# A change to a kernel

A Trainium2 kernel in raw Bass. Each change is traced through the code before it is run; then its result is given, and at the end why.

## The inputs

From the reference program:

~~~python
D_MODEL = 2048
BATCH = 1
SEQ = 512
DEPTH = 1
SB_HEADS = 8
SB_HEAD_DIM = 128
SB_WIDTH = SB_HEADS * SB_HEAD_DIM
SB_BLOCK = 128
HG_HEADS = 8
HG_KEY_DIM = 128
HG_VAL_DIM = 128
HG_K_WIDTH = HG_HEADS * HG_KEY_DIM
HG_V_WIDTH = HG_HEADS * HG_VAL_DIM
HG_CHUNK = 64
IN_COLS = 3 * SB_WIDTH + 2 * HG_K_WIDTH + 2 * HG_V_WIDTH + 2 * D_MODEL
D_FF = 5632
CONV_WIDTH = 3
EPS = 1e-6
kernel_name = "hybrid_stickbreaking_hgrn2_convffn"
_drawn_inputs = setup_inputs
def setup_inputs(seed: int = 0) -> dict:
    key = jax.random.key(seed)
    ks = jax.random.split(key, 16)
    f32 = jnp.float32
    nrm = lambda k, shape, s: jax.random.normal(k, shape, f32) * s
    return {
        "x": nrm(ks[0], (BATCH, SEQ, D_MODEL), 1.0),
        "g_mix": 1.0 + nrm(ks[1], (DEPTH, D_MODEL), 0.02),
        "w_in": nrm(ks[2], (DEPTH, D_MODEL, IN_COLS), D_MODEL ** -0.5),
        "g_q": 1.0 + nrm(ks[3], (DEPTH, SB_HEAD_DIM), 0.02),
        "g_k": 1.0 + nrm(ks[4], (DEPTH, SB_HEAD_DIM), 0.02),
        "lb_logits": nrm(ks[5], (DEPTH + 1, HG_K_WIDTH), 0.5),
        "g_hg_out": 1.0 + nrm(ks[6], (DEPTH, HG_VAL_DIM), 0.02),
        "p_a": nrm(ks[7], (DEPTH, SB_WIDTH, D_MODEL), SB_WIDTH ** -0.5),
        "p_b": nrm(ks[8], (DEPTH, HG_V_WIDTH, D_MODEL), HG_V_WIDTH ** -0.5),
        "w_o": nrm(ks[9], (DEPTH, D_MODEL, D_MODEL), D_MODEL ** -0.5),
        "g_ffn": 1.0 + nrm(ks[10], (DEPTH, D_MODEL), 0.02),
        "w_up": nrm(ks[11], (DEPTH, D_MODEL, 2 * D_FF), D_MODEL ** -0.5),
        "conv_w": nrm(ks[12], (DEPTH, CONV_WIDTH, 2 * D_FF), CONV_WIDTH ** -0.5),
        "conv_b": nrm(ks[13], (DEPTH, 2 * D_FF), 0.02),
        "w_down": nrm(ks[14], (DEPTH, D_FF, D_MODEL), D_FF ** -0.5),
    }
def setup_inputs(seed=0):
    import zlib
    import numpy as np
    out = dict(_drawn_inputs(seed))
    spreads = {}
    factors = {'g_mix': 4.102,
     'g_q': 28.393,
     'g_k': 26.674,
     'lb_logits': 2.908,
     'g_hg_out': 8.0,
     'g_ffn': 13.263,
     'conv_b': 13.085}
    for name, (base, spread) in spreads.items():
        noise = np.random.default_rng([zlib.crc32(name.encode()), seed]).standard_normal(out[name].shape)
        drawn = base * np.exp(spread * noise) if base else spread * noise
        out[name] = __import__('jax').numpy.asarray(drawn.astype(out[name].dtype))
    for name, factor in factors.items():
        out[name] = (out[name] * factor).astype(out[name].dtype)
    return out
~~~

## The kernel

This version passes the check below. Parts that the changes do not touch are left out, as marked.

~~~python
import numpy as np
import concourse.bass as bass
from concourse import mybir
F32 = mybir.dt.float32
F32R = mybir.dt.float32r
I32 = mybir.dt.int32
ALU = mybir.AluOpType
ACT = mybir.ActivationFunctionType
P = 128
SEQ = 512
DM = 2048
KT = DM // P
HEADS = 8
FF = 5632
FT = FF // P
EPS = 1e-6
SCALE = float(P) ** -0.5
MASKED = -(2.0 ** 100)
UK = 8
UC = UK * P
WSLOTS = 4
LEAD = 2
NB = SEQ // P
LEVELS = 7
HEAD_UNITS = 22
HEAD_TILES = 11
HEADS_PER_BODY = 2
# ... lines 28 to 31 left out
GROUP = 4
# ... lines 33 to 35 left out
HALF = SEQ // 2
KP = KT // 2
CYCLE = KP + GROUP
RING = 6
SC = 4 * P
WC = 7 * P
GROUPS_F = [[0, 1]] + [list(range(4 * g + 2, 4 * g + 6)) for g in range(10)] + [[FT - 2, FT - 1]]
STAGES, END_STAGES, END = 2, 8, 168
def feed_forward_slots():
    def whole(c, g):
        nonlocal d
        d += 1
        return (c, d - 1, GROUPS_F[g], True, True)
# ... lines 49 to 55 left out
    def pair(c):
        nonlocal d
        d += 2
        return [("down", [(c, d - 2, GROUPS_F[10], True, False)]),
                ("down", [(c, d - 2, GROUPS_F[11], False, True), (c + 1, d - 1, GROUPS_F[11], True, False)]),
                ("down", [(c + 1, d - 1, GROUPS_F[10], False, True)])]
# ... lines 62 to 64 left out
TABLE = feed_forward_slots()
SLOTS = len(TABLE)
LOOP0, BODY, LOOPS = 56, 96, 4
LOOP_END = LOOP0 + LOOPS * BODY
UPS = [sum(t[0] == "up" for t in TABLE[:n]) for n in range(SLOTS + 1)]
START_F = [TABLE.index(("up", f, 0)) for f in range(FT)]
assert SLOTS == 528 and TABLE[LOOP0] == ("up", 6, 0) and TABLE[LOOP_END] == ("up", 38, 0)
DOWNS = sorted((d, c) for t in TABLE if t[0] == "down" for c, d, _, _, last in t[1] if last)
# ... lines 73 to 76 left out
PRODUCTS = [(A11, B11, 0, 0), (S2, T2, 0, 1), (A12, B21, 1, 0), (S4, B22, 1, 1),
# ... lines 78 to 81 left out
ROW = [0, 512, 896, 1152, 1280]
P_MIX, P_FFN, P_CONV = 0, KT, 2 * KT
P_LB0 = P_CONV + 2 * FT * 4
P_LB1 = P_LB0 + HEADS
P_GQ = P_LB1 + HEADS
P_GK, P_GH = P_GQ + 1, P_GQ + 2
NPAR = P_GQ + 3
EXP_LN_SET, SIGMOID_SET = 6, 2
DVE_STEPS1, ACT_STEPS1 = 110, 18
class Steps:
    def __init__(self, eng, sem):
        self.eng, self.sem, self.base, self.n = eng, sem, 0, 0
    def did(self, ins):
        ins.then_inc(self.sem, 1)
        self.n += 1
    def wait(self, back=0):
        self.eng.wait_ge(self.sem, self.base + (self.n - back))
def build_program(nc, x_t, wstream, wslots, params, out_t):
    gates_dram = nc.dram_tensor("gates_scratch", (KT, 2, P, SEQ), F32, kind="Internal").ap()
    base = (nc.sbuf_base + 63) // 64 * 64
    T = SEQ * 4
    def sb(name, cols, at, dt=F32):
        return nc.alloc_sbuf_tensor_at(name, [P, cols], dt, offset=base + at)
# ... lines 105 to 121 left out
    NZ = ROW[4]
# ... lines 123 to 128 left out
    S = sb("S", NB * SEQ, at)
    cq = sb("cq", 6 * P, at + NB * T)
    kc = sb("kc", SEQ, at + NB * T + 4 * 6 * P)
    pre = sb("pre", SEQ, at + NB * T + 4 * 6 * P + T)
    suf = sb("suf", SEQ, at + NB * T + 4 * 6 * P + 2 * T)
    assert at + NB * T + 4 * 6 * P + 3 * T <= R4
# ... lines 135 to 143 left out
    hb = [sb(f"hb{j}", SEQ, tile[10 + j]) for j in range(2)]
    c0 = R4 + 12 * T
    ident = sb("ident", P, c0)
    ntri_r = sb("ntri_r", P, c0 + 4 * P, F32R)
    nones_r = sb("nones_r", P, c0 + 8 * P, F32R)
    ident_r = sb("ident_r", P, c0 + 12 * P, F32R)
    nmask_r = sb("nmask_r", P, c0 + 16 * P, F32R)
    ones_r = sb("ones_r", P, c0 + 20 * P, F32R)
    lmask = sb("lmask", LEVELS * 64, c0 + 24 * P)
    c1 = c0 + 24 * P + 4 * LEVELS * 64
    K = 1024
    ring_at = [0, 7 * K, 14 * K, 21 * K, R1 + 46 * K, R1 + 53 * K]
    w4_raw = [sb(f"w4_raw{j}", WC, a) for j, a in enumerate(ring_at)]
    w4_lo = [sb(f"w4_lo{j}", WC, a, F32R) for j, a in enumerate(ring_at)]
    w4_hi = [sb(f"w4_hi{j}", WC, a + 4 * WC, F32R) for j, a in enumerate(ring_at)]
    VC = 7 * HALF
    kp_at = [R2 + 8 * VC * j for j in range(4)] + [32 * K, R1, R1 + 32 * K, R1 + 14 * K]
    v_hi = [sb(f"v_hi{j}", VC, a, F32R) for j, a in enumerate(kp_at)]
    v_lo = [sb(f"v_lo{j}", VC, a + 4 * VC, F32R) for j, a in enumerate(kp_at)]
    assert 32 * K + 8 * VC + T <= R1 and kp_at[3] + 8 * VC + 4 * T <= R4 and R1 + 64 * K == R2
    vr_at = [R4 - 4 * T, R4 - 2 * T, tile[2]]
    v_raw = [sb(f"v_raw{j}", 2 * SEQ, a) for j, a in enumerate(vr_at)]
    t_raw = sb("t_raw", 4 * HALF, c0)
    assert c0 + 2 * T <= c1
    s_at = [R1 + 28 * K, R1 + 60 * K, R4 - 4 * T, R4 - 2 * T] + [R4 + 2 * T * j for j in range(4)]
    s_hi = [sb(f"s_hi{j}", SEQ, a, F32R) for j, a in enumerate(s_at)]
    s_raw = [sb(f"s_raw{j}", SEQ, a + T) for j, a in enumerate(s_at)]
    s_lo = [sb(f"s_lo{j}", SEQ, a + T, F32R) for j, a in enumerate(s_at)]
    PAD = 2
    a_pad = [sb("a_gate", SEQ + PAD, tile[8]), sb("a_val", SEQ + PAD, tile[8] + T + 32)]
    y_gate, y_val = sb("y_gate", SEQ, tile[10] + 64), sb("y_val", SEQ, tile[11] + 64)
    stage = [sb(f"stage{j}", SEQ, c0 + 64 + T * j) for j in range(STAGES)]
    assert c0 + 64 + STAGES * T <= c1
    stage_end = [sb(f"stage_end{j}", SEQ, R2 + T * j) for j in range(END_STAGES)]
    u_sum, v_sum, g_sum = sb("u_sum", HALF, 28 * K), sb("v_sum", HALF, 29 * K), sb("g_sum", SEQ, 30 * K)
    r_tok4 = sb("r_tok4", SEQ, 46 * K)
    c0 = c1
    ones = sb("ones", P, c0)
    c0 += 4 * P
    par = sb("par", NPAR, c0)
    c0 = (c0 + 4 * NPAR + 31) // 32 * 32
    lb = sb("lb", 4 * HEADS, c0)
    c0 += 16 * HEADS
    gq_s = sb("gq_s", 1, c0)
    wait_cell = sb("wait_cell", 1, c0 + 32)
    c0 += 64
    assert base + c0 <= nc.sbuf_usable_end
    ntri, nones, nmask = (sb(n, P, tile[j]) for j, n in enumerate(("ntri", "nones", "nmask")))
    bank = [nc.alloc_psum_tensor(f"bank{j}", [P, SEQ], F32) for j in range(8)]
    Z = bank[2:6]
    misc_a, misc_b = bank[6], bank[7]
    BANKS2, BANKS3 = [2, 3, 4, 5], [6, 7]
    sem = nc.alloc_semaphore
    w_in_slot = [sem(f"w_in_slot{j}") for j in range(WSLOTS)]
    w_hi_ready, w_ready = sem("w_hi_ready"), sem("w_ready")
    unit_done = sem("unit_done")
    tile_out = sem("tile_out")
    par_in = sem("par_in")
    x_arrived = [sem(f"x_arrived{j}") for j in range(8)]
    const_step, const_ready = sem("const_step"), sem("const_ready")
    u_hi_ready, u_ready, x_sq_ready = sem("u_hi_ready"), sem("u_ready"), sem("x_sq_ready")
    sumsq_ready, rms_sum, rms_ms, rms_rs, rms_step = (
        sem(n) for n in ("sumsq_ready", "rms_sum", "rms_ms", "rms_rs", "rms_step"))
    lb_exp, lb_max = sem("lb_exp"), sem("lb_max")
    sq_hi_ready, sq_ready, ssq_done, ms_ready, rs_ready = (
        sem("sq_hi_ready"), sem("sq_ready"), sem("ssq_done"), sem("ms_ready"), sem("rs_ready"))
    qk_ready, vt_done, vt_ready = sem("qk_ready"), sem("vt_done"), sem("vt_ready")
    z_done, log1p_ready, sp_ready = sem("z_done"), sem("log1p_ready"), sem("sp_ready")
    sp_hi_ready, sp_lo_ready, c_done, prob_ready = (
        sem("sp_hi_ready"), sem("sp_lo_ready"), sem("c_done"), sem("prob_ready"))
    mix_done, sig_ready, silu_done = sem("mix_done"), sem("sig_ready"), sem("silu_done")
    xl_ready, lev_done, sel_ready, cross_ready = (
        sem("xl_ready"), sem("lev_done"), sem("sel_ready"), sem("cross_ready"))
    yb_ready = sem("yb_ready")
    gate_stored = [sem(f"gate_stored{j}") for j in range(2)]
    y_hi_ready, y_ready = sem("y_hi_ready"), sem("y_ready")
    gate_in = [sem(f"gate_in{j}") for j in range(2)]
    gate_sig, m_raw_ready, m_hi_ready, m_ready = (
        sem("gate_sig"), sem("m_raw_ready"), sem("m_hi_ready"), sem("m_ready"))
    xr_in = [sem(f"xr_in{j}") for j in range(2)]
    h_stored = [sem(f"h_stored{j}") for j in range(2)]
    h_sq_ready, v_raw_ready, t_step, t_ready, v_hi_ready, v_ready = (
        sem("h_sq_ready"), sem("v_raw_ready"), sem("t_step"), sem("t_ready"), sem("v_hi_ready"), sem("v_ready"))
    w4_in = [sem(f"w4_in{j}") for j in range(RING)]
    w4_step, w4_sums, w4_hi_ready, w4_ready, slot_done = (
        sem("w4_step"), sem("w4_sums"), sem("w4_hi_ready"), sem("w4_ready"), sem("slot_done"))
    p1_ready, up_out, first_out, a_ready, dve4_step = (
        sem("p1_ready"), sem("up_out"), sem("first_out"), sem("a_ready"), sem("dve4_step"))
# ... lines 232 to 238 left out
    def cols(t, j, n=SEQ):
        return t[:, bass.ds(j * n, n)] if not isinstance(j, int) else t[:, j * n:(j + 1) * n]
    def col(t, j):
        return t[:, bass.ds(j, 1)] if not isinstance(j, int) else t[:, j:j + 1]
    def place(n):
        if isinstance(n, int):
            return n, n % RING, n // RING + 1
        i, c = n
        at_ = LOOP0 + c
        return i * BODY + at_, at_ % RING, i * (BODY // RING) + (at_ // RING + 1)
    def entry(n):
        return TABLE[n] if isinstance(n, int) else TABLE[LOOP0 + n[1]]
    def later(n, k):
        return n + k if isinstance(n, int) else (n[0], n[1] + k)
    def is_up(n):
        return entry(n)[0] == "up"
    def exists(n):
        return not isinstance(n, int) or n < SLOTS
    def ups_before(n):
        return UPS[n] if isinstance(n, int) else n[0] * (UPS[LOOP0 + BODY] - UPS[LOOP0]) + UPS[LOOP0 + n[1]]
    def group_of(n, f):
        return f if isinstance(n, int) else n[0] * 8 + f
    def stage_of(d):
        if d < END:
            return stage[d % STAGES], added[d % STAGES], 16 * (d // STAGES + 1)
        j = (d - END) % END_STAGES
        return stage_end[j], added[STAGES + j], 16 * ((d - END) // END_STAGES + 1)
    def down_of(n, d):
        return d if isinstance(n, int) else n[0] * 32 + d
    def diagonal(m):
        a = S[:, 0:1]
        if m == 0:
            return bass.AP(tensor=a.tensor, offset=a.offset, ap=[list(a.ap[0]), [SEQ + P, NB], [1, P]])
        return bass.AP(tensor=a.tensor, offset=a.offset + m,
                       ap=[list(a.ap[0]), [SEQ + P, NB], [2 * m, 64 // m], [1, m]])
    def halves(t, m, c=SEQ):
        return t[:, 0:c].rearrange("p (g two r) -> p g two r", two=2, r=m)
    LEVEL_AT = {0: (0, 0), 1: (0, 256), 2: (1, 0), 3: (1, 256), 4: (0, 0), 5: (0, 256), 6: (1, 0)}
    ROUND = [(0, 1, 2, 3), (4, 5, 6)]
    with nc.Block() as block:
        @block.sync
        def _(sp_):
            def load_unit(n, slot):
                sp_.dma_start(w_raw[slot][:, :], wstream[n, :, :]
                              if isinstance(n, int) else wstream[bass.ds(n, 1), :, :]
                              .rearrange("o p c -> (o p) c")).then_inc(w_in_slot[slot], 16)
            def load_slot(n, ring):
                sp_.dma_start(w4_raw[ring][:, 0:SC], wslots[n, :, :]
                              if isinstance(n, int) else wslots[bass.ds(n, 1), :, :]
                              .rearrange("o p c -> (o p) c")).then_inc(w4_in[ring], 16)
            XC = KT * SEQ // 8
            sp_.dma_start(par[:, :], params).then_inc(par_in, 16)
            load_unit(0, 0)
            for e in range(8):
                sp_.dma_start(x_in[:, e * XC:(e + 1) * XC], x_t[:, e * XC:(e + 1) * XC]).then_inc(x_arrived[e], 16)
                if e in (2, 5, 7):
                    load_unit({2: 1, 5: 2, 7: 3}[e], {2: 1, 5: 2, 7: 3}[e])
            with sp_.Fori(1, START4 // WSLOTS) as r:
                for slot in range(WSLOTS):
                    sp_.wait_ge(unit_done, r * WSLOTS + (slot + 1))
                    load_unit(r * WSLOTS + slot, slot)
            for n in range(RING):
                sp_.wait_ge(unit_done, WSLOTS + START4 - WSLOTS + min(n, WSLOTS - 1) + 1)
                load_slot(n, n)
            with sp_.Fori(0, SLOTS // RING - 1) as r:
                for ring in range(RING):
                    sp_.wait_ge(slot_done, r * RING + (ring + 1))
                    load_slot(r * RING + (RING + ring), ring)
        @block.gpsimd
        def _(pool):
            n = 0
            def step(ins):
                nonlocal n
                ins.then_inc(const_step, 1)
                n += 1
                pool.wait_ge(const_step, n)
            step(pool.memset(ones[:, :], 1.0))
            step(pool.memset(nones[:, :], -1.0))
            step(pool.memset(nmask[:, :], MASKED))
            step(pool.affine_select(out=ident[:, :], in_=ones[:, :], compare_op=ALU.is_equal, fill=0.0,
                                    base=0, pattern=[[-1, P]], channel_multiplier=1))
            step(pool.affine_select(out=ntri[:, :], in_=nones[:, :], compare_op=ALU.is_ge, fill=0.0,
                                    base=0, pattern=[[-1, P]], channel_multiplier=1))
            step(pool.affine_select(out=nmask[:, :], in_=nmask[:, :], compare_op=ALU.is_ge, fill=0.0,
                                    base=0, pattern=[[-1, P]], channel_multiplier=1))
            for L in range(LEVELS):
                m, g = 1 << L, 64 >> L
                mv = lmask[:, L * 64:(L + 1) * 64].rearrange("p (j r) -> p j r", j=g)
                ov = ones[:, 0:64].rearrange("p (j r) -> p j r", j=g)
                step(pool.affine_select(out=mv, in_=ov, compare_op=ALU.is_ge, fill=0.0,
                                        base=0, pattern=[[-2 * m, g], [0, m]], channel_multiplier=1))
                step(pool.affine_select(out=mv, in_=mv, compare_op=ALU.is_ge, fill=0.0,
                                        base=m - 1, pattern=[[2 * m, g], [0, m]], channel_multiplier=-1))
            pool.sem_inc(const_ready, 1)
            with pool.Fori(0, HEADS) as h:
                for k in range(4):
                    j, which = k % 2, k // 2
                    pool.wait_ge(tile_out, h * HEAD_TILES + (2 + 7 + k + 1))
                    pool.dma_start(gates_dram[bass.ds(h * 2 + j, 1), which, :, :].rearrange("o p c -> (o p) c"),
# ... lines 338 to 340 left out
            def load_gates(c, j):
                src = gates_dram[c, :, :, :] if isinstance(c, int) else \
                    gates_dram[bass.ds(c, 1), :, :, :].rearrange("o a p c -> (o a) p c")
                pool.dma_start(g_in[j][:, :].rearrange("p (a c) -> p a c", a=2),
                               src.rearrange("a p c -> p a c")).then_inc(gate_in[j], 16)
# ... lines 346 to 355 left out
                for j in range(2):
                    pool.wait_ge(tile_out, r * 2 + (2 + TILES3 + j + 1))
                    pool.dma_start(cols(out_t, r * 2 + j), hb[j][:, :]).then_inc(h_stored[j], 16)
                    pool.dma_start(xr[j][:, :], cols(x_t, r * 2 + (j + 2))).then_inc(xr_in[j], 16)
            for j in range(2):
                c = KT - 2 + j
                pool.wait_ge(tile_out, 2 + TILES3 + c + 1)
                pool.dma_start(cols(out_t, c), hb[j][:, :]).then_inc(h_stored[j], 16)
            for j in range(2):
                pool.wait_ge(h_stored[j], 16 * KT // 2)
            pool.sem_inc(stage_free, STAGES)
            seen = 0
            for d, c in DOWNS:
                buf, done, _ = stage_of(d)
                pool.wait_ge(down_out, GROUP + d + 1)
                pool.dma_start(out_t[:, c * SEQ:(c + 1) * SEQ], buf[:, :], accum_op=ALU.add).then_inc(done, 16)
                while seen < (d if d < END else d - END_STAGES + 2):
                    _, done, value = stage_of(seen)
                    pool.wait_ge(done, value)
                    pool.sem_inc(stage_free, 1)
                    seen += 1
            for d in range(seen, len(DOWNS)):
                _, done, value = stage_of(d)
                pool.wait_ge(done, value)
        @block.scalar
        def _(act):
            steps = Steps(act, act_step)
            def split_hi(n, slot, arrived):
                act.wait_ge(w_in_slot[slot], arrived)
                act.wait_ge(unit_done, n + 1)
                act.activation(w_hi[slot][:, :], w_raw[slot][:, :], ACT.Copy).then_inc(w_hi_ready, 1)
            def split_ahead(start, i, body, p):
                q = p + LEAD
                if isinstance(i, int):
                    n = start + i * body + q
                    if WSLOTS <= n < START4:
                        split_hi(n, n % WSLOTS, 16 * (n // WSLOTS + 1))
                else:
                    assert start % WSLOTS == 0 and body % WSLOTS == 0
                    split_hi(i * body + (start + q), q % WSLOTS,
                             i * (16 * body // WSLOTS) + 16 * ((start + q) // WSLOTS + 1))
            act.wait_ge(par_in, 16)
            XC = KT * SEQ // 4
            def squares(c):
                act.activation(x_sq[:, c * XC:(c + 1) * XC], x_in[:, c * XC:(c + 1) * XC],
                               ACT.Square).then_inc(x_sq_ready, 1)
            split_hi(0, 0, 16)
            for k in range(KT):
                if k % 2 == 0:
                    act.wait_ge(x_arrived[k // 2], 16)
                act.activation(cols(u_hi, k), cols(x_in, k), ACT.Copy,
                               scale=col(par, P_MIX + k)).then_inc(u_hi_ready, 1)
                if k == 5:
                    split_hi(1, 1, 16)
            split_hi(2, 2, 16)
            squares(0)
            squares(1)
            split_hi(3, 3, 16)
            squares(2)
            squares(3)
            act.wait_ge(lb_max, 2)
            act.activation(lb[:, 0:2 * HEADS], lb[:, 2 * HEADS:4 * HEADS], ACT.Exp).then_inc(lb_exp, 1)
            def load_tables(table_set):
                act.add_instruction(mybir.InstLoadActFuncSet(name=nc.get_next_instruction_name(),
                                                             act_func_set_id=table_set, engine=act.engine))
            def inv_sqrt_start(ready, value, done):
                act.wait_ge(ready, value)
                steps.did(act.activation(rs[:, :], ms[:, :], ACT.Ln))
                steps.wait()
                act.activation(rs[:, :], rs[:, :], ACT.Exp, scale=-0.5).then_inc(done, 1)
            def squares_of(x, hi):
                steps.did(act.activation(sq[:, :], x, ACT.Square))
                steps.wait()
                act.activation(hi[:, :], sq[:, :], ACT.Copy).then_inc(sq_hi_ready, 1)
            def phase1_body(i):
                for hh in range(HEADS_PER_BODY):
                    def per(a, b):
                        return i * (HEADS_PER_BODY * a) + (hh * a + b)
                    def tile_ready(t):
                        act.wait_ge(tile_out, per(HEAD_TILES, 2 + t + 1))
                    late = int(isinstance(i, int) and hh == 0)
                    for p in range(HEAD_UNITS):
                        split_ahead(0, i, BODY1, hh * HEAD_UNITS + p)
                        if p == 0:
                            load_tables(EXP_LN_SET)
# ... lines 441 to 454 left out
                        if late and p == 9:
                            act.wait_ge(vt_done, per(2, 1))
                            act.activation(v_tok[:, :], misc_b[:, :], ACT.Copy).then_inc(vt_ready, 1)
                        if p == 6 + 3 * late:
                            act.wait_ge(z_done, per(1, 1))
# ... lines 460 to 466 left out
                        if p == 7 + 3 * late:
                            act.wait_ge(sp_ready, per(1, 1))
                            act.activation(sp_hi[:, :], sp[:, :], ACT.Copy).then_inc(sp_hi_ready, 1)
                        if p == 8 and not late:
                            act.wait_ge(vt_done, per(2, 1))
                            act.activation(v_tok[:, :], misc_b[:, :], ACT.Copy).then_inc(vt_ready, 1)
                        if p == 9 + 3 * late:
                            act.wait_ge(c_done, per(1, 1))
# ... lines 475 to 477 left out
                            tile_ready(3)
                            act.activation(pre[:, :], pre[:, :], ACT.Sigmoid).then_inc(sig_ready, 1)
                            tile_ready(4)
                            act.activation(rs[:, :], qn[:, :], ACT.Sigmoid).then_inc(sig_ready, 1)
                        if p == 10 + 3 * late:
                            act.wait_ge(mix_done, per(2, 1))
                            act.activation(cols(y_raw, per(1, 0)), misc_a[:, :], ACT.Copy).then_inc(act_step, 1)
                            steps.n += 1
                        if p == 12 + late:
                            act.wait_ge(vt_done, per(2, 2))
                            act.activation(v_tok[:, :], misc_b[:, :], ACT.Copy).then_inc(vt_ready, 1)
                        if p == 13 + late:
                            tile_ready(6)
                            act.wait_ge(silu_done, per(2, 1))
                            act.activation(rs[:, :], og[:, :], ACT.Sigmoid).then_inc(sig_ready, 1)
                        if p == 15 + late:
                            act.wait_ge(lev_done, per(2, 2))
                            act.activation(S[:, P:SEQ], Z[2][:, 0:3 * P], ACT.Copy)
                            act.activation(S[:, SEQ + 2 * P:2 * SEQ], Z[3][:, 0:2 * P], ACT.Copy)
                            act.activation(S[:, 2 * SEQ + 3 * P:3 * SEQ], Z[3][:, 2 * P:3 * P],
                                           ACT.Copy).then_inc(cross_ready, 1)
                        if p == 17 + late:
                            act.wait_ge(mix_done, per(2, 2))
                            act.activation(cols(y_raw, per(1, HEADS)), misc_b[:, :], ACT.Copy)
                            squares_of(misc_b[:, :], sq_hi[1])
                        if p == 18 + late:
# ... lines 504 to 511 left out
            YC = GROUP * SEQ
            for c in range(4):
# ... lines 514 to 517 left out
                act.activation(y_hi[:, c * YC:(c + 1) * YC], y_raw[:, c * YC:(c + 1) * YC],
                               ACT.Copy).then_inc(y_hi_ready, 1)
            load_tables(SIGMOID_SET)
            with act.Fori(0, KT // 2) as i:
                for c in range(2):
                    for p in range(2):
# ... lines 524 to 527 left out
                        if p == 1:
                            act.wait_ge(m_raw_ready, i * 2 + (c + 1))
                            act.activation(cols(m_hi, i * 2 + c), cols(m_raw, i * 2 + c),
                                           ACT.Copy).then_inc(m_hi_ready, 1)
            def tile3(c):
                i = c // 2
                act.wait_ge(tile_out, 2 + TILES3 + c + 1)
                if c % 2 == 0 and i >= 3:
                    act.wait_ge(v_ready, i - 2)
                at_ = SEQ * (1 - c % 2)
                act.activation(v_raw[i % 3][:, at_:at_ + SEQ], hb[c % 2][:, :], ACT.Copy,
                               scale=col(par, P_FFN + c)).then_inc(v_raw_ready, 1)
                act.activation(sq[:, :], hb[c % 2][:, :], ACT.Square).then_inc(h_sq_ready, 1)
            def hi_kp(i):
                act.wait_ge(t_ready, i + 1)
                act.activation(v_hi[i][:, 0:3 * HALF], v_raw[i % 3][:, 0:3 * HALF], ACT.Copy)
                act.activation(v_hi[i][:, 3 * HALF:VC], t_raw[:, :], ACT.Copy).then_inc(v_hi_ready, 1)
            def hi_slot(n):
                if exists(n):
                    at_, ring, loads = place(n)
                    if is_up(n):
                        act.wait_ge(w4_sums, ups_before(n) + 1)
                    else:
                        act.wait_ge(w4_in[ring], loads * 16)
                    width = WC if is_up(n) else SC
                    act.activation(w4_hi[ring][:, 0:width], w4_raw[ring][:, 0:width], ACT.Copy).then_inc(w4_hi_ready, 1)
            for i in range(KP - 1):
                for p in range(4):
# ... lines 556 to 569 left out
            def p1_copy(n, f):
                act.wait_ge(slot_done, place(n)[0] - n_since(n, f))
                if f > 1:
                    act.wait_ge(first_out, 1)
                    act.wait_ge(up_out, group_of(n, f - 1))
                elif f > 0:
                    act.wait_ge(up_out, 1)
                b0 = 4 * (f == 1)
                act.activation(g_sum[:, 0:HALF], bank[b0][:, 0:HALF], ACT.Copy).then_inc(p1_ready, 1)
            def n_since(n, f):
                return (n if isinstance(n, int) else LOOP0 + n[1]) - (START_F[f] + KP)
            def conv_term(n, f, which):
                fn = group_of(n, f)
                act.wait_ge(a_ready, fn * 2 + (which + 1))
                if f > 0:
                    act.wait_ge(s_raw_ready, fn)
                at_ = fn * 4 + (P_CONV + 4 * FT * which)
                act.activation((y_gate, y_val)[which][:, :], a_pad[which][:, PAD:PAD + SEQ], ACT.Identity,
                               scale=col(par, at_ + 2), bias=col(par, at_ + 3)).then_inc(conv_start, 1)
            def silu(n, f):
                act.wait_ge(conv_ready, group_of(n, f + 1))
                act.activation(y_gate[:, :], y_gate[:, :], ACT.Silu).then_inc(silu_ready, 1)
            def s_high(n, f):
                act.wait_ge(s_raw_ready, group_of(n, f + 1))
                act.activation(s_hi[f % 8][:, :], s_raw[f % 8][:, :], ACT.Copy).then_inc(s_hi_ready, 1)
            def take_down(n, d, slots_done):
                act.wait_ge(slot_done, slots_done)
                if d < END:
                    act.wait_ge(stage_free, down_of(n, d + 1))
                elif d >= END + END_STAGES:
                    act.wait_ge(stage_free, STAGES + d - END_STAGES + 1)
                act.activation(stage_of(d)[0][:, :], bank[GROUP + d % GROUP][:, :], ACT.Copy).then_inc(down_out, 1)
            act.sem_inc(down_out, GROUP)
            def position(n):
# ... lines 604 to 678 left out
        def _(dve):
            steps = Steps(dve, dve_step)
            def split_lo(n, slot):
                dve.wait_ge(w_hi_ready, n + 1)
                dve.tensor_tensor(w_lo[slot][:, :], w_raw[slot][:, :], w_hi[slot][:, :].bitcast(F32),
                                  ALU.subtract).then_inc(w_ready, 1)
            def split_ahead(start, i, body, p):
                q = p + LEAD
                if isinstance(i, int):
                    n = start + i * body + q
                    if WSLOTS < n < START4:
                        split_lo(n, n % WSLOTS)
                else:
                    split_lo(i * body + (start + q), q % WSLOTS)
            dve.sem_inc(tile_out, 2)
            dve.wait_ge(par_in, 16)
            steps.did(dve.tensor_scalar(gq_s[:, :], col(par, P_GQ), SCALE, None, ALU.mult))
            steps.did(dve.tensor_tensor(lb[:, 0:HEADS], par[:, P_LB0:P_LB0 + HEADS],
                                        par[:, P_LB1:P_LB1 + HEADS], ALU.max))
            steps.wait()
            for j, at_ in enumerate((P_LB0, P_LB1)):
                dve.tensor_tensor(lb[:, (2 + j) * HEADS:(3 + j) * HEADS], par[:, at_:at_ + HEADS],
                                  lb[:, 0:HEADS], ALU.subtract).then_inc(lb_max, 1)
            XC = KT * SEQ // 4
            split_lo(0, 0)
            for k in range(KT):
                dve.wait_ge(u_hi_ready, k + 1)
                dve.scalar_tensor_tensor(out=cols(u_lo, k), in0=cols(x_in, k), scalar=col(par, P_MIX + k),
                                         in1=cols(u_hi, k).bitcast(F32), op0=ALU.mult,
                                         op1=ALU.subtract).then_inc(u_ready, 1)
                if k == 7:
                    split_lo(1, 1)
            split_lo(2, 2)
            dve.wait_ge(const_ready, 1)
            dve.tensor_copy(ident_r[:, :], ident[:, :])
            dve.tensor_copy(ntri_r[:, :], ntri[:, :])
            dve.tensor_copy(nones_r[:, :], nones[:, :])
            dve.tensor_copy(ones_r[:, :], ones[:, :])
            steps.did(dve.tensor_copy(nmask_r[:, :], nmask[:, :]))
            dve.wait_ge(x_sq_ready, 2)
            steps.did(dve.tensor_tensor(x_sq[:, 0:XC], x_sq[:, 0:XC], x_sq[:, XC:2 * XC], ALU.add))
            split_lo(3, 3)
            dve.wait_ge(x_sq_ready, 4)
            steps.did(dve.tensor_tensor(x_sq[:, 2 * XC:3 * XC], x_sq[:, 2 * XC:3 * XC],
                                        x_sq[:, 3 * XC:4 * XC], ALU.add))
            steps.wait()
            steps.did(dve.tensor_tensor(x_sq[:, 0:XC], x_sq[:, 0:XC], x_sq[:, 2 * XC:3 * XC], ALU.add))
            split_lo(4, 0)
            steps.wait()
            steps.did(dve.tensor_tensor(x_sq[:, 0:XC // 2], x_sq[:, 0:XC // 2], x_sq[:, XC // 2:XC], ALU.add))
            steps.wait()
            dve.tensor_tensor(sq[:, :], x_sq[:, 0:SEQ], x_sq[:, SEQ:2 * SEQ], ALU.add).then_inc(sumsq_ready, 1)
            dve.wait_ge(lb_exp, 1)
            steps.did(dve.tensor_tensor(lb[:, 2 * HEADS:3 * HEADS], lb[:, 0:HEADS], lb[:, HEADS:2 * HEADS], ALU.add))
            steps.wait()
            steps.did(dve.reciprocal(lb[:, 3 * HEADS:4 * HEADS], lb[:, 2 * HEADS:3 * HEADS]))
            steps.wait()
            steps.did(dve.tensor_tensor(lb[:, 0:HEADS], lb[:, 0:HEADS], lb[:, 3 * HEADS:4 * HEADS], ALU.mult))
            steps.wait()
            steps.did(dve.tensor_scalar(lb[:, HEADS:2 * HEADS], lb[:, 0:HEADS], -1.0, 1.0, ALU.mult, ALU.add))
            STEPS0 = steps.n
            def mean_square(psum, width, done):
                dve.tensor_scalar(ms[:, :], psum[:, :], 1.0 / width, EPS, ALU.mult, ALU.add).then_inc(done, 1)
            def newton(st, out):
                st.did(dve.tensor_tensor(tmp[:, :], rs[:, :], rs[:, :], ALU.mult))
                st.wait()
                st.did(dve.tensor_tensor(tmp[:, :], tmp[:, :], ms[:, :], ALU.mult))
                st.wait()
                st.did(dve.tensor_scalar(tmp[:, :], tmp[:, :], -0.5, 1.5, ALU.mult, ALU.add))
                st.wait()
                st.did(dve.tensor_tensor(out, tmp[:, :], rs[:, :], ALU.mult))
                st.wait()
            rms_steps = Steps(dve, rms_step)
            def token_mean(k, psum):
                dve.wait_ge(rms_sum, k)
                mean_square(psum, DM, rms_ms)
            def token_factor(k, out):
                dve.wait_ge(rms_rs, k)
                newton(rms_steps, out)
            def level(L):
                m = 1 << L
                X = halves(xl[:, L * SEQ:(L + 1) * SEQ], m)
                F_, G_ = halves(pre, m), halves(suf, m)
                Q, K = halves(qn, m), halves(kn, m)
                g = SEQ // (2 * m)
                if L == 0:
                    steps.did(dve.tensor_copy(G_[:, :, 0, :], F_[:, :, 1, :]))
                    steps.did(dve.tensor_copy(X[:, :, 0, :], K[:, :, 0, :]))
                else:
                    steps.did(dve.tensor_tensor(X[:, :, 0, :], K[:, :, 0, :], G_[:, :, 0, :], ALU.mult))
# ... lines 769 to 792 left out
            def last_gate(i, hh):
                def before(a):
                    return i * (HEADS_PER_BODY * a) + hh * a
                dve.wait_ge(gate_stored[1], before(32) - 16)
                dve.wait_ge(unit_done, before(HEAD_UNITS) + WSLOTS)
                dve.tensor_tensor(g_out[1][:, :], bank[(hh * HEAD_TILES - 1) % 2][:, :], r_tok[:, :],
                                  ALU.mult).then_inc(tile_out, 1)
            def phase1_body(i):
                for hh in range(HEADS_PER_BODY):
                    def per(a, b):
                        return i * (HEADS_PER_BODY * a) + (hh * a + b)
                    def take(t, out):
                        dve.wait_ge(unit_done, per(HEAD_UNITS, WSLOTS + 2 * t + 2))
                        b = t if late and t < 4 else (hh * HEAD_TILES + t) % 2
                        dve.tensor_tensor(out, bank[b][:, :], r_tok[:, :], ALU.mult).then_inc(tile_out, 1)
                    def normed(k, x, gain):
                        dve.wait_ge(rs_ready, per(3, k))
                        newton(steps, tmp[:, :])
                        return dve.scalar_tensor_tensor(out=x, in0=x, scalar=gain, in1=tmp[:, :],
                                                        op0=ALU.mult, op1=ALU.mult)
                    def squares_lo(k):
                        dve.wait_ge(sq_hi_ready, per(3, k))
                        dve.tensor_tensor(sq_lo[:, :], sq[:, :], sq_hi[k == 3][:, :].bitcast(F32),
                                          ALU.subtract).then_inc(sq_ready, 1)
                    def gate_out(t):
                        j = (t - 7) % 2
                        stores = per(32, 16 * ((t - 7) // 2))
                        if not isinstance(stores, int) or stores:
                            dve.wait_ge(gate_stored[j], stores)
                        take(t, g_out[j][:, :])
                    late = int(isinstance(i, int) and hh == 0)
                    for p in range(HEAD_UNITS):
                        split_ahead(0, i, BODY1, hh * HEAD_UNITS + p)
                        if p == 0 and not late:
                            last_gate(i, hh)
                        if late and p == 4:
                            token_mean(1, misc_b)
                        if late and p == 5:
                            token_factor(1, r_tok[:, :])
                        if p == (5 if late else 1):
                            take(0, qn[:, :])
                            if late:
                                take(1, kn[:, :])
                            squares_lo(1)
                            if late:
                                take(2, v_in[:, :])
                                take(3, pre[:, :])
                        if p == 3 and not late:
                            take(1, kn[:, :])
                            squares_lo(2)
                            normed(1, qn[:, :], gq_s[:, :]).then_inc(qk_ready, 1)
                        if p in ((6, 7, 19) if late else (2, 4, 18)):
                            k = {6: 1, 7: 2, 19: 3}[p] if late else {2: 1, 4: 2, 18: 3}[p]
                            if k == 2 and late:
                                squares_lo(2)
                                normed(1, qn[:, :], gq_s[:, :]).then_inc(qk_ready, 1)
                            dve.wait_ge(ssq_done, per(3, k))
                            mean_square(misc_a, P, ms_ready)
                        if p == (8 if late else 5):
                            normed(2, kn[:, :], col(par, P_GK)).then_inc(qk_ready, 1)
                            if not late:
                                take(2, v_in[:, :])
                        if p == 7 + 3 * late:
                            if not late:
                                take(3, pre[:, :])
                            dve.wait_ge(log1p_ready, per(1, 1))
                            for b in range(NB):
                                ins = dve.scalar_tensor_tensor(out=sp[:, ROW[b]:ROW[b + 1]], in0=Z[b][:, b * P:SEQ],
                                                               scalar=0.0, in1=za[:, ROW[b]:ROW[b + 1]],
                                                               op0=ALU.max, op1=ALU.add)
                            ins.then_inc(sp_ready, 1)
                        if p == 8 + 3 * late:
                            dve.wait_ge(sp_hi_ready, per(1, 1))
                            dve.tensor_tensor(sp_lo[:, :], sp[:, :], sp_hi[:, :].bitcast(F32),
                                              ALU.subtract).then_inc(sp_lo_ready, 1)
                        if p == 9 + 2 * late:
                            take(4, qn[:, :])
                            dve.memset(suf[:, :], 1.0)
                        if p == 10 + 2 * late:
                            dve.wait_ge(sig_ready, per(3, 1))
                            steps.did(dve.tensor_scalar(pre[:, :], pre[:, :], col(lb, per(1, HEADS)),
                                                        col(lb, per(1, 0)), ALU.mult, ALU.add))
                            dve.wait_ge(sig_ready, per(3, 2))
                            dve.tensor_tensor(qn[:, :], qn[:, :], rs[:, :], ALU.mult).then_inc(silu_done, 1)
                            steps.wait()
                            steps.did(dve.tensor_scalar(kn[:, :], pre[:, :], -1.0, 1.0, ALU.mult, ALU.add))
                            steps.wait()
                            dve.wait_ge(silu_done, per(2, 1))
                        if p == 11 + late:
                            take(5, v_in[:, :])
                            level(0)
                            level(1)
                        if p == 12 + late:
                            level(2)
                            level(3)
                            dve.sem_inc(xl_ready, 1)
                        if p == 13 + late:
                            take(6, og[:, :])
                            level(4)
                            level(5)
                        if p == 14 + late:
                            dve.wait_ge(lev_done, per(2, 1))
                            dve.wait_ge(mix_done, per(2, 1))
                            dve.wait_ge(sig_ready, per(3, 3))
                            dve.tensor_tensor(og[:, :], og[:, :], rs[:, :], ALU.mult).then_inc(silu_done, 1)
                            select(0)
                            level(6)
                            steps.did(dve.tensor_tensor(cq[:, 3 * P:4 * P], qn[:, 2 * P:3 * P], pre[:, 2 * P:3 * P], ALU.mult))
                            steps.did(dve.tensor_tensor(cq[:, 5 * P:6 * P], qn[:, 3 * P:4 * P], pre[:, 3 * P:4 * P], ALU.mult))
                            steps.did(dve.tensor_tensor(cq[:, 0:P], qn[:, P:2 * P], pre[:, P:2 * P], ALU.mult))
                            steps.did(dve.tensor_tensor(kc[:, 0:3 * P], kn[:, 0:3 * P], suf[:, 0:3 * P], ALU.mult))
                            steps.wait(2)
                            steps.did(dve.tensor_scalar(cq[:, 4 * P:5 * P], cq[:, 5 * P:6 * P],
                                                        pre[:, 3 * P - 1:3 * P], None, ALU.mult))
                            steps.did(dve.tensor_scalar(cq[:, P:2 * P], cq[:, 3 * P:4 * P],
                                                        pre[:, 2 * P - 1:2 * P], None, ALU.mult))
                            steps.wait()
                            dve.tensor_scalar(cq[:, 2 * P:3 * P], cq[:, 4 * P:5 * P],
                                              pre[:, 2 * P - 1:2 * P], None, ALU.mult).then_inc(xl_ready, 1)
                        if late and p == 16:
                            gate_out(7)
# ... lines 914 to 922 left out
                        if p == 19 + late:
                            yb = cols(y_raw, per(1, HEADS))
                            steps.did(normed(3, yb, col(par, P_GH)))
                            steps.wait()
                            dve.wait_ge(silu_done, per(2, 2))
# ... lines 928 to 936 left out
            YC = GROUP * SEQ
# ... lines 938 to 966 left out
            def tile3(c):
                j, i = c % 2, c // 2
                done = START3 + 2 * c + 2 if i < KP - 1 else START4 - 1 + j
                dve.wait_ge(xr_in[j], 16 * i + 16)
                if i > 0:
                    dve.wait_ge(h_stored[j], 16 * i)
                dve.wait_ge(unit_done, WSLOTS + done)
                dve.tensor_tensor(hb[j][:, :], bank[BANKS3[j]][:, :], xr[j][:, :], ALU.add).then_inc(tile_out, 1)
                dve.wait_ge(h_sq_ready, c + 1)
                steps.wait()
                steps.did(dve.tensor_tensor(og[:, :], og[:, :], sq[:, :], ALU.add))
            def part(t, j, n=1):
                return t[:, j * HALF:(j + n) * HALF]
# ... lines 980 to 990 left out
            def lo_kp(i):
                dve.wait_ge(v_hi_ready, i + 1)
                dve.tensor_tensor(part(v_lo[i], 0, 3), part(v_raw[i % 3], 0, 3), part(v_hi[i], 0, 3).bitcast(F32),
                                  ALU.subtract)
                dve.tensor_tensor(part(v_lo[i], 3, 4), t_raw[:, :], part(v_hi[i], 3, 4).bitcast(F32),
                                  ALU.subtract).then_inc(v_ready, 1)
            def blocks(t, j, n=1):
                return t[:, j * P:(j + n) * P]
# ... lines 999 to 1013 left out
            def lo_slot(n):
                if exists(n):
                    at_, ring, loads = place(n)
                    width = WC if is_up(n) else SC
                    dve.wait_ge(w4_hi_ready, at_ + 1)
                    dve.tensor_tensor(w4_lo[ring][:, 0:width], w4_raw[ring][:, 0:width],
                                      w4_hi[ring][:, 0:width].bitcast(F32), ALU.subtract).then_inc(w4_ready, 1)
# ... lines 1021 to 1051 left out
            def take_up(n, f):
                fn = group_of(n, f)
                b0 = 4 * (f == 1)
                dve.wait_ge(dve4_step, fn * DVE_STEPS4 + 2)
                dve.tensor_tensor(a_pad[1][:, PAD:PAD + SEQ].rearrange("p (a c) -> p a c", a=2),
                                  v_sum[:, :].unsqueeze(1).broadcast_to((P, 2, HALF)),
                                  bank[b0 + 2][:, :].rearrange("p (a c) -> p a c", a=2), ALU.add).then_inc(dve4_step, 1)
                dve.wait_ge(dve4_step, fn * DVE_STEPS4 + 3)
                dve.tensor_tensor(a_pad[0][:, PAD:PAD + SEQ], bank[b0 + 1][:, :], g_sum[:, :],
                                  ALU.add).then_inc(first_out if f == 1 else up_out, 1)
# ... lines 1062 to 1072 left out
            def conv_tap(n, f, which, tap):
# ... lines 1074 to 1080 left out
                ins = dve.scalar_tensor_tensor(out=y[:, :], in0=a_pad[which][:, PAD - 2 + tap:PAD - 2 + tap + SEQ],
                                               scalar=col(par, at_ + tap), in1=y[:, :], op0=ALU.mult, op1=ALU.add)
                if tap == 1:
                    ins.then_inc(dve4_step, 1)
# ... lines 1085 to 1088 left out
            def product(n, f):
                fn = group_of(n, f)
                dve.wait_ge(silu_ready, fn + 1)
                dve.wait_ge(dve4_step, fn * DVE_STEPS4 + 7)
                dve.tensor_tensor(s_raw[f % 8][:, :], y_gate[:, :], y_val[:, :],
                                  ALU.mult).then_inc(s_raw_ready, 1)
            def s_low(n, f):
                k = f % 8
                dve.wait_ge(s_hi_ready, group_of(n, f + 1))
                dve.tensor_tensor(s_lo[k][:, :], s_raw[k][:, :], s_hi[k][:, :].bitcast(F32),
                                  ALU.subtract).then_inc(s_ready, 1)
# ... lines 1100 to 1186 left out
            def three(out, slot, kk, hi, lo, first, last):
                wh = w_hi[slot][:, kk * P:(kk + 1) * P]
                wl = w_lo[slot][:, kk * P:(kk + 1) * P]
                nc.tensor.matmul(out, wh, hi, start=first, stop=False)
                nc.tensor.matmul(out, wh, lo, start=False, stop=False)
                return nc.tensor.matmul(out, wl, hi, start=False, stop=last)
            def unit(n, slot, b, hi, lo, k0, first, last, ready=None, step=None, halfway=None):
                pe.wait_ge(w_ready, n + 1)
                for kk in range(UK):
                    if ready is not None and kk % step == 0:
                        pe.wait_ge(ready, (k0 + kk) // step + 1)
                    ins = three(bank[b][:, :], slot, kk, cols(hi, k0 + kk), cols(lo, k0 + kk),
                                first and kk == 0, last and kk == UK - 1)
                    if halfway is not None and kk == UK // 2 - 1:
                        halfway()
                ins.then_inc(unit_done, 1)
            def sum_squares(out, x):
                return nc.tensor.matmul(out[:, :], ones[:, :], x, start=True, stop=True)
            def sum_split_squares(hi):
                nc.tensor.matmul(misc_a[:, :], ones_r[:, :], hi[:, :], start=True, stop=False)
                return nc.tensor.matmul(misc_a[:, :], ones_r[:, :], sq_lo[:, :], start=False, stop=True)
            def to_tokens():
                for b in range(NB):
                    ins = nc.tensor.transpose(misc_b[:, b * P:(b + 1) * P], v_in[:, b * P:(b + 1) * P], ident[:, :])
                ins.then_inc(vt_done, 1)
            def mix(out):
                for b in range(NB):
                    ins = nc.tensor.matmul(out[:, b * P:SEQ], v_tok[:, b * P:(b + 1) * P],
                                           S[:, b * SEQ + b * P:(b + 1) * SEQ], start=b == 0, stop=b == NB - 1,
                                           skip_group_check=True)
                ins.then_inc(mix_done, 1)
            def levels(rnd):
                for L in ROUND[rnd]:
                    m = 1 << L
                    zb, at_ = LEVEL_AT[L]
                    for b in range(NB):
                        blk = xl[:, L * SEQ + b * P:L * SEQ + (b + 1) * P]
                        right = halves(blk, m, P)[:, :, 1, :]
                        dst = Z[zb][:, at_ + b * 64:at_ + (b + 1) * 64].rearrange("p (j r) -> p j r", r=m)
                        ins = nc.tensor.matmul(dst, blk, right, start=True, stop=True)
                return ins
            def sum_x():
                pe.wait_ge(const_step, 1)
                pe.wait_ge(sumsq_ready, 1)
                sum_squares(misc_b, sq[:, :]).then_inc(rms_sum, 1)
            def phase1_body(i):
                for hh in range(HEADS_PER_BODY):
                    def per(a, b):
                        return i * (HEADS_PER_BODY * a) + (hh * a + b)
# ... lines 1236 to 1304 left out
            def unit3(i, p, c, half):
                if half == 0:
                    pe.wait_ge(tile_out, i * 2 + (TILES3 + c + 1))
                pe.wait_ge(m_ready, UK * (half + 1))
                unit(i * 4 + (START3 + p), p, BANKS3[c], m_hi, m_lo, UK * half, half == 0, half == 1)
# ... lines 1310 to 1349 left out
            def slot4(n):
                if is_up(n):
                    up_slot(n)
                else:
                    down_slot(n)
                if isinstance(n, int) and n == 3:
                    pe.wait_ge(tile_out, 2 + TILES3 + KT)
                    pe.wait_ge(sumsq_ready, 2)
                    sum_squares(bank[7], tmp[:, :]).then_inc(rms_sum, 1)
# ... lines 1359 to 1365 left out
def column_tiles(w):
    k, n = w.shape
    return w.reshape(k // UC, UK, P, n // P, P).transpose(3, 0, 2, 1, 4).reshape(n // P, k // UC, P, UC)
def weight_stream(w_in, p_a, p_b, w_o):
    s = np.empty((START4, P, UC), np.float32)
    wi = column_tiles(w_in)
    H = HEADS
# ... lines 1373 to 1394 left out
def channels(a):
    return a.reshape(-1, P).T
def kernel(x, g_mix, w_in, g_q, g_k, lb_logits, g_hg_out, p_a, p_b, w_o, g_ffn, w_up, conv_w, conv_b, w_down):
# ... lines 1398 to 1413 left out
    args = [nc.dram_tensor(n, a.shape, F32, kind="ExternalInput").ap() for n, a in arrays.items()]
    out = nc.dram_tensor("out_t", (P, KT * SEQ), F32, kind="ExternalOutput").ap()
# ... lines 1416 to 1419 left out
~~~

## The check

Each version is built for the chip and then run in the instruction-level simulator with its race detector on. The run must end, and the outputs must be finite and agree with the reference within bounds. A version can fail by a data race, a semaphore race, a deadlock, NaN or inf, wrong values, a read of memory that it has not written, or a refusal by the build. The simulator fills memory that was never written with NaN and refuses most reads of bytes that still belong to an earlier tile. The race detector takes semaphore waits and drains, with what follows from them, as order. Queue order serves between TensorE's matmuls and transposes, except in the row-tile case below; on another engine it does not order a compute instruction's write after an earlier compute instruction's read, whatever the distance. It also counts as data races, when nothing orders them, two engines on one PSUM bank and 32-partition quadrant, reads included; two matmuls from different row tiles of one tiling mode into one bank and quadrant; and two Pool instructions in which different Q7 cores both read or both write the same 16 partitions, the cores being counted from each operand's start partition. A wait on an engine's compute instruction covers its earlier compute instructions. Most reads of SBUF or PSUM bytes last written under another tensor's name are refused, padding included.

## Change 1, to the kernel above

~~~diff
--- before.py
+++ after.py
@@ -186,7 +186,8 @@
     c0 += 16 * HEADS
     gq_s = sb("gq_s", 1, c0)
     wait_cell = sb("wait_cell", 1, c0 + 32)
-    c0 += 64
+    first_cell = sb("first_cell", 1, c0 + 64)
+    c0 += 96
     assert base + c0 <= nc.sbuf_usable_end
     ntri, nones, nmask = (sb(n, P, tile[j]) for j, n in enumerate(("ntri", "nones", "nmask")))
     bank = [nc.alloc_psum_tensor(f"bank{j}", [P, SEQ], F32) for j in range(8)]
@@ -291,8 +292,10 @@
             load_unit(0, 0)
             for e in range(8):
                 sp_.dma_start(x_in[:, e * XC:(e + 1) * XC], x_t[:, e * XC:(e + 1) * XC]).then_inc(x_arrived[e], 16)
-                if e in (2, 5, 7):
-                    load_unit({2: 1, 5: 2, 7: 3}[e], {2: 1, 5: 2, 7: 3}[e])
+                if e == 2:
+                    load_unit(1, 1)
+            load_unit(2, 2)
+            load_unit(3, 3)
             with sp_.Fori(1, START4 // WSLOTS) as r:
                 for slot in range(WSLOTS):
                     sp_.wait_ge(unit_done, r * WSLOTS + (slot + 1))
@@ -395,6 +398,7 @@
                     split_hi(i * body + (start + q), q % WSLOTS,
                              i * (16 * body // WSLOTS) + 16 * ((start + q) // WSLOTS + 1))
             act.wait_ge(par_in, 16)
+            act.activation(first_cell[:, :], par[:, 0:1], ACT.Copy)
             XC = KT * SEQ // 4
             def squares(c):
                 act.activation(x_sq[:, c * XC:(c + 1) * XC], x_in[:, c * XC:(c + 1) * XC],
@@ -721,9 +725,9 @@
             dve.wait_ge(x_sq_ready, 4)
             steps.did(dve.tensor_tensor(x_sq[:, 2 * XC:3 * XC], x_sq[:, 2 * XC:3 * XC],
                                         x_sq[:, 3 * XC:4 * XC], ALU.add))
+            split_lo(4, 0)
             steps.wait()
             steps.did(dve.tensor_tensor(x_sq[:, 0:XC], x_sq[:, 0:XC], x_sq[:, 2 * XC:3 * XC], ALU.add))
-            split_lo(4, 0)
             steps.wait()
             steps.did(dve.tensor_tensor(x_sq[:, 0:XC // 2], x_sq[:, 0:XC // 2], x_sq[:, XC // 2:XC], ALU.add))
             steps.wait()
@@ -836,7 +840,6 @@
                             squares_lo(1)
                             if late:
                                 take(2, v_in[:, :])
-                                take(3, pre[:, :])
                         if p == 3 and not late:
                             take(1, kn[:, :])
                             squares_lo(2)
@@ -848,6 +851,8 @@
                                 normed(1, qn[:, :], gq_s[:, :]).then_inc(qk_ready, 1)
                             dve.wait_ge(ssq_done, per(3, k))
                             mean_square(misc_a, P, ms_ready)
+                        if late and p == 8:
+                            take(3, pre[:, :])
                         if p == (8 if late else 5):
                             normed(2, kn[:, :], col(par, P_GK)).then_inc(qk_ready, 1)
                             if not late:
@@ -865,7 +870,7 @@
                             dve.wait_ge(sp_hi_ready, per(1, 1))
                             dve.tensor_tensor(sp_lo[:, :], sp[:, :], sp_hi[:, :].bitcast(F32),
                                               ALU.subtract).then_inc(sp_lo_ready, 1)
-                        if p == 9 + 2 * late:
+                        if p == 9 + late:
                             take(4, qn[:, :])
                             dve.memset(suf[:, :], 1.0)
                         if p == 10 + 2 * late:
~~~

### Trace

1. Hunks, in order.
   - SBUF: `first_cell` [P,1] at c0+64, and `c0 += 96` where it was 64.
   - Sync queue: unit 1 still goes after x piece 2; units 2 and 3 go after piece 7. Touches `w_raw[2]`, `w_raw[3]`, `w_in_slot[2]`, `w_in_slot[3]`.
   - Scalar: a Copy of `par[:, 0:1]` into `first_cell` after `par_in`.
   - Vector: `split_lo(4, 0)` moves ahead of one `steps.wait()` and one x_sq add. Touches `w_lo[0]`, `w_ready`.
   - Vector, late head only: `take(3, pre)` moves from p==5 to p==8. Touches bank 3, `pre`, `tile_out`.
   - Vector: `take(4, qn)` and the memset of `suf` go from `9 + 2 * late` to `9 + late`, so late 11 becomes 10 and other heads stay at 9. Touches bank 0, `qn`, `suf`, `tile_out`.

2. Space. R1 is left out, but `r_tok4` ends at 48K and the assert wants R1 ≥ 48K. With R1=48K, R2=112K, and R4=176K from `kp_at[3] + 8*VC + 4*T <= R4`, the sum is: c0 = 180224+24576 = 204800; c1 = +3072+1792 = 209664; ones 210176; NPAR = 32+352+16+3 = 403, giving 211788, rounded 211808; lb 211936; old end 212000, new end 212032. If usable SBUF ends at 208 KiB = 212992, some 960 bytes remain less base. The exact R4 and base are not printed, so the total is an estimate; growth is 32 bytes.

3. `first_cell` spans c0+64 to c0+68, clear of `wait_cell` (c0+32 to c0+36) and `gq_s`. The Copy reads par column 0, landed by `act.wait_ge(par_in, 16)`. Both operands are fp32 SBUF [P,1], legal on ScalarE. Nobody reads the cell and no semaphore is raised, so `steps` and `act_step` stay as they were.

4. Loads. Could a missing early load block anything? Scalar takes unit 1 at k==5 (still issued after x piece 2), then all x pieces up to `x_arrived[7]`, then `split_hi(2, 2, 16)` and later `split_hi(3, 3, 16)`. The sync queue has no wait before loads 2 and 3, since the first is in the Fori. Each slot has its own semaphore reaching 16, and the Fori's loads 4.. come after on the same slots, gated by `unit_done`. Nothing in the reordered run waits.

5. `split_lo(4, 0)` waits `w_hi_ready` ≥ 5. ScalarE gives the fifth at late p=2: `split_hi(4, 0, 32)` after `unit_done` ≥ 5, and with the WSLOTS base that is unit 0 done, so `w_lo[0]` is free. Could that now hang because the x_sq add follows it? Before the change it already preceded the sum that raises `sumsq_ready`. The one add it jumps over raises only `dve_step`, through `steps.did`. No printed scalar or PE line waits for `dve_step`, and any PE wait on `sumsq_ready` stood behind this split before too. The following `steps.wait()` still waits for n including both partial adds, so the combine reads finished data. Step counts do not change.

6. `take(3)` at late p=8: b=3, wait `unit_done` ≥ 4+6+2 = 12, so units 0..7 are done. Is bank 3 still unread when the Z products overwrite it (`Z = bank[2:6]`, Z[1] is bank 3)? The PE body is left out, but Z needs normalised `kn`, whose signal is `normed(2, ...).then_inc(qk_ready, 1)`, at p==8 too. The new block is printed above it, so the read comes first, and a wait on `qk_ready` 2 covers the earlier vector instruction. A Z matmul issued without waiting for that signal would already have read unfinished `kn`.

7. Order of `tile_out`. Takes 0,1,2 give 3,4,5; take 3 gives 6 at p=8; take 4 gives 7. The sequence of tiles is kept, and `tile_ready(3)` (≥6) on ScalarE stands at late p=12. `pre` is next read by the Sigmoid there, after its write. Writing `pre` later than before leaves earlier readers of those bytes further behind.

8. Could the delayed 6 deadlock with PE? Before p=8 VectorE waits `ssq_done` 2 at p=7. Suppose PE waits `tile_out` ≥ 6 ahead of unit 10 (tile 5, bank 1). Unit 10 needs `w_ready` 11, raised by `split_lo(10)` at vector p=8, itself after the `ssq_done` 2 wait. So in the passing version ssq 2 already came before unit 10 and no loop forms there. For tile 4 (units 8 and 9, bank 0), the bank only needs take 0. The exact PE wait is left out; one of ≥6 placed before ssq 2 would hang, but no printed line shows it.

9. ScalarE between: `split_hi(10)` at p=8 needs `unit_done` 11, unit 6, which predates unit 7. ScalarE's late p==9 copies misc_b after `vt_done`, which needs `v_in` from take 2, still at p=5. Closed.

10. `take(4)` at late p=10 overwrites `qn`. Are the Z matmuls through with it? In the same p, above it, stands `dve.wait_ge(log1p_ready, per(1, 1))`. ScalarE waits `z_done` at p == 6+3 = 9; its log1p instructions are left out, but they read Z and so follow that wait. The chain z_done → log1p_ready → take(4) orders the PE reads before the write.

11. Vector's own accesses of `qn`. `normed(1)` reads and writes it at p=7; `normed(2)` runs `newton(steps, ...)` afterwards, whose `st.wait()` covers all earlier vector instructions. ScalarE's square of `qn` precedes `sq_hi_ready` 1, awaited in `squares_lo(1)`. The lost order through `sp_hi_ready` therefore protects nothing of `qn`.

12. `take(4)` waits `unit_done` 14, units 8 and 9. Now `sp_lo` (p=11) comes after it: could PE want `sp_lo_ready` before unit 9? In the old p=11, `split_ahead` ran first: `split_lo(13)` needs `w_hi_ready` 14, whose `split_hi(13)` waits `unit_done` 14. So unit 9 already had to finish before `sp_lo`. No new cycle.

13. `suf` memset at p=10. Its bytes follow `pre` in a region whose overlays are left out. Printed za, sp and Z are live beside `pre` in other heads. Readers of phase 0 data (x_in, x_sq) were closed by `x_sq_ready` 4 and the lb steps' waits. First use of `suf` is in `level(0)` at p=12, behind the p=12 steps wait, which covers the memset.

14. ScalarE at p=12 writes `rs` from `qn` after `tile_ready(4)`, ≥7. It stands after the `c_done` wait, so the earlier 7 does not let it start sooner; vector's last read of `rs`, `newton` for `kn`, precedes anyway. Bank 0's next units (tile 6) need take 4 alone.

15. Weighed: no fault appears. The riskiest access is the early overwrite of `qn`, closed by `dve.wait_ge(log1p_ready, per(1, 1))`; next is bank 3, closed by the order of `take(3)` before the `qk_ready` increment. Residual risk lies in the unseen PE waits on `tile_out` and in hidden overlays. The forecast is that the version passes.

Verdict before the run: it passes the check (chance of passing: 84 in 100).

### Result

The version passed the check. It also gave the right result on a Trainium2 chip.

## Why change 1 passed

A near version failed with a data race:

~~~text
PsumBankConflict: PSUM bank conflict (core 0): PE WRITE(bank3) and the earlier DVE READ(bank3) both use PSUM bank 3, partitions 0-31, and nothing orders them: the earlier instruction is DVE instruction #68 and engine PE is only synchronized with DVE instructions through #67.
Prior Instruction I-4038 : DVE TensorTensor wait:S[unit_done]>=12 out=[dt.float32@pre_79_set:[[512, 128], [1, 512]]] in=[dt.float32@bank3_set:[[512, 128], [1, 512]], dt.float32@r_tok_89_set:[[512, 128], [1, 512]]] op=AluOpType.mult  update:S[tile_out]++1
[cut]
~~~

From that version to this one:

~~~diff
--- before.py
+++ after.py
@@ -852,10 +852,10 @@
                             dve.wait_ge(ssq_done, per(3, k))
                             mean_square(misc_a, P, ms_ready)
+                        if late and p == 8:
+                            take(3, pre[:, :])
                         if p == (8 if late else 5):
                             normed(2, kn[:, :], col(par, P_GK)).then_inc(qk_ready, 1)
                             if not late:
                                 take(2, v_in[:, :])
-                        if late and p == 8:
-                            take(3, pre[:, :])
                         if p == 7 + 3 * late:
                             if not late:
~~~

The moved `take(3, pre[:, :])` is where this could most easily have broken. It reads bank 3, which is also `Z[1]` of `Z = bank[2:6]`, and PE later overwrites it with the score products. What holds is program order at late p == 8: `if late and p == 8:` stands above `normed(2, kn[:, :], col(par, P_GK)).then_inc(qk_ready, 1)`. By the check's rule, a wait on an engine's compute instruction covers its earlier compute instructions, so PE's wait on that `qk_ready` increment also covers the bank 3 read.

The near version puts `take(3)` just below that `normed`. Its message names the read as DVE instruction #68, with `wait:S[unit_done]>=12` and `out=` the tile `pre`, while PE is "only synchronized with DVE instructions through #67". #67 is very likely the `qk_ready` increment of `normed(2)`, and the PE write very likely a Z product; PE's wait line is not printed. Swapping the two blocks makes the read the earlier one.

The PSUM page of the Trainium skill says a TensorE write beside a VectorE access on one bank and quadrant is not arbitrated by the hardware and raises an error. This version also gave the right result on the chip; no chip run of the near version is shown.

The trace in hindsight. Step 6 decided it: it named bank 3 as `Z[1]`, the `qk_ready` increment of `normed(2)`, and the place of `take(3)` above it, which is exactly what the near version lacks. Recounted: `take(3)` waits 4 + 6 + 2 = 12, as the message prints; `tile_out` runs 3, 4, 5, 6, 7; `take(4)` waits 14. Steps 6 and 8 rest on the PE body, step 10 on the left-out log1p lines, steps 2 and 13 on unprinted addresses. The result settles step 8's doubt about a PE wait on `tile_out`, step 2's space and step 13's overlays as far as the check sees them.

To carry over. When a PSUM read is moved later on VectorE, find the increment that releases PE to overwrite that bank, and check that the read still stands before the instruction carrying it.
